# A change to a kernel

A Trainium2 kernel in raw Bass. Each change is traced through the code before it is run; then its result is given, and at the end why.

## The inputs

From the reference program:

~~~python
D_MODEL = 1024
BATCH = 1
SEQ = 512
DEPTH = 2
N_A = (DEPTH + 1) // 2
N_B = DEPTH - N_A
GLA_HEADS = 4
QK_DIM = D_MODEL // 2
V_DIM = D_MODEL
DK = QK_DIM // GLA_HEADS
DV = V_DIM // GLA_HEADS
GATE_RANK = 16
GATE_NORMALIZER = 16.0
CHUNK = 64
A_IN_DIM = 2 * QK_DIM + V_DIM + GATE_RANK + V_DIM
SB_HEADS = 16
SB_HEAD_DIM = D_MODEL // SB_HEADS
SB_DIM = SB_HEADS * SB_HEAD_DIM
Q_BLOCK = 128
N_GROUPS = 4
EXPERTS_PER_GROUP = 4
N_EXPERTS = N_GROUPS * EXPERTS_PER_GROUP
TOP_K = 2
D_EXPERT = D_MODEL // 2
RMS_EPS = 1e-6
kernel_name = "yoco_gla_stickbreaking_hmoe"
_drawn_inputs = setup_inputs
def setup_inputs(seed: int = 0) -> dict:
    key = jax.random.key(seed)
    ks = iter(jax.random.split(key, 32))
    f32 = jnp.float32
    def nrm(shape, scale):
        return jax.random.normal(next(ks), shape, f32) * scale
    def gain(shape):
        return 1.0 + 0.01 * jax.random.normal(next(ks), shape, f32)
    D = D_MODEL
    return {
        "x": jax.random.normal(next(ks), (BATCH, SEQ, D), f32),
        "a_norm": gain((N_A, D)),
        "a_w_in": nrm((N_A, D, A_IN_DIM), D ** -0.5),
        "a_w_gk2": nrm((N_A, GATE_RANK, QK_DIM), GATE_RANK ** -0.5),
        "a_b_gk2": nrm((N_A, QK_DIM), 0.01),
        "a_o_norm": gain((N_A, DV)),
        "a_w_out": nrm((N_A, V_DIM, D), V_DIM ** -0.5),
        "kv_norm": gain((D,)),
        "w_kv": nrm((D, 2 * SB_DIM), D ** -0.5),
        "b_norm": gain((N_B, D)),
        "b_w_q": nrm((N_B, D, SB_DIM), D ** -0.5),
        "b_w_out": nrm((N_B, SB_DIM, D), SB_DIM ** -0.5),
        "m_norm": gain((DEPTH, D)),
        "m_w_group": nrm((DEPTH, D, N_GROUPS), D ** -0.5),
        "m_b_group": nrm((DEPTH, N_GROUPS), 0.01),
        "m_w_expert": nrm((DEPTH, D, N_EXPERTS), D ** -0.5),
        "m_b_expert": nrm((DEPTH, N_EXPERTS), 0.01),
        "m_w_gate": nrm((DEPTH, N_EXPERTS, D, D_EXPERT), D ** -0.5),
        "m_w_up": nrm((DEPTH, N_EXPERTS, D, D_EXPERT), D ** -0.5),
        "m_w_down": nrm((DEPTH, N_EXPERTS, D_EXPERT, D), D_EXPERT ** -0.5),
        "final_norm": gain((D,)),
    }
def setup_inputs(seed=0):
    import zlib
    import numpy as np
    out = dict(_drawn_inputs(seed))
    spreads = {}
    factors = {'a_b_gk2': 3.748,
     'kv_norm': 4.57,
     'b_norm': 7.94,
     'm_b_group': 2.79,
     'm_b_expert': 3.998,
     'final_norm': 5.898}
    for name, (base, spread) in spreads.items():
        noise = np.random.default_rng([zlib.crc32(name.encode()), seed]).standard_normal(out[name].shape)
        drawn = base * np.exp(spread * noise) if base else spread * noise
        out[name] = __import__('jax').numpy.asarray(drawn.astype(out[name].dtype))
    for name, factor in factors.items():
        out[name] = (out[name] * factor).astype(out[name].dtype)
    return out
~~~

## The kernel

This version passes the check below. Parts that the changes do not touch are left out, as marked.

~~~python
from contextlib import ExitStack
import concourse.bass as bass
import numpy as np
from concourse import mybir
F32 = mybir.dt.float32
F32R = mybir.dt.float32r
BF16 = mybir.dt.bfloat16
I32 = mybir.dt.int32
U32 = mybir.dt.uint32
ALU = mybir.AluOpType
ACT = mybir.ActivationFunctionType
AX = mybir.AxisListType
P = 128
D = 1024
T = 512
NT = T // P
KT = D // P
# ... lines 18 to 24 left out
NCH = T // CHUNK
SH, SD = 16, 64
PAIRS = SH // 2
ZW = [T - P * i for i in range(NT)]
ZA, ZB, ZG = slice(0, 2 * T), slice(2 * T, 3 * T), slice(3 * T, 5 * T)
ZPARTS = [ZA, ZB, ZG]
ZC = 5 * T // 2
# ... lines 32 to 42 left out
STEPS_OVER = (T - 1) // CAP
XG = 4
STEPS = 4
BK = 4
BN = 512
# ... lines 48 to 62 left out
def trunk(nc, x, a_norm, a_w_in, a_w_gk2, a_b_gk2, a_o_norm, a_w_out, kv_norm, w_kv, b_norm, b_w_q,
          b_w_out, m_norm, m_w_group, m_b_group, m_w_expert, m_b_expert, m_w_gate, m_w_up, m_w_down,
          final_norm, out):
    with ExitStack() as ctx:
# ... lines 67 to 70 left out
        rows = nc.dram_tensor("normed_rows", [T, D], F32).ap()
# ... lines 72 to 76 left out
        xn = sb("xn", [P, NT, D])
        with nc.sbuf_tensor("xT_f", [P, 4, BW], F32) as xT_f:
            pass
        xT_hi = sb("xT_hi", [P, KT, T], F32R)
        xT_lo = sb("xT_lo", [P, KT, T], F32R)
# ... lines 82 to 92 left out
        with nc.sbuf_tensor("pad_r", [P, 14336 + DV], F32R) as pad_r:
# ... lines 94 to 96 left out
        pad = sb("pad", [P, 14336 + DV])
# ... lines 98 to 101 left out
        before = sb("before", [P, P], BF16)
# ... lines 103 to 122 left out
        over = sb("over", [1, MAX_OVER + 1], I32)
        def region(start, width):
            return pad[:, start:start + width]
        raw_slots = [raw[:, s, :] for s in range(RAW)]
        hi_slots, lo_slots = ([w[:, s, :] for s in range(SPLIT)] for w in (w_hi, w_lo))
        pair_slots = [t[:, 2 * n:2 * n + 2, :] for t in (raw, w_f, xT_f) for n in range(2)]
        pair_slots.append(xn[:, :, :].rearrange("p (b i) n -> p b (i n)", b=2))
        for layer in range(LAYERS):
            hi_slots.append(pad_r[:, 4096 * layer:4096 * layer + BW])
            lo_slots.append(pad_r[:, 4096 * layer + BW:4096 * layer + 2 * BW])
        qT = region(0, 2048).rearrange("p (h t) -> p h t", h=GH)
        kT = region(2048, 2048).rearrange("p (h t) -> p h t", h=GH)
        kinv = region(4096, 2048).rearrange("p (h t) -> p h t", h=GH)
        gate = region(6144, 2048).rearrange("p (h t) -> p h t", h=GH)
        lrT = pad[0:RANK, 4096:4096 + T]
        wgk2 = pad[0:RANK, 4096 + T:4096 + 2 * T]
        v = region(8192, 4096).rearrange("p (i n) -> p i n", i=NT)
        states = [region(n, 1024).rearrange("p (h e) -> p h e", h=GH) for n in (12288, 13312, 2048, 3072)]
        reset = region(12288, T)
        onorm = region(14336, DV)
        sg = raw[:, 2:4, :].rearrange("p s n -> p (s n)").rearrange("p (i n) -> p i n", i=NT)
        cum = xn[:, 0:2, :].rearrange("p a (b t) -> p (a b) t", b=2)
        kT1 = region(0, 4096).rearrange("p (q t) -> p q t", q=KT)
        qT1 = region(4096, 4096).rearrange("p (q t) -> p q t", q=KT)
# ... lines 147 to 152 stand in the diff
        xg = pad[0:CAP, 3072:3072 + D]
        sil2, hid2, y2 = region(4096, 3 * P), region(4608, 3 * P), region(5120, 6 * P)
        xe = [s_f[:, ZC * n:ZC * n + KT * CAP].rearrange("p (k c) -> p k c", k=KT) for n in range(2)]
        he = [s_f[:, n:n + BK * CAP].rearrange("p (k c) -> p k c", k=BK) for n in (ZC + KT * CAP, KT * CAP)]
        sil = pad[0:CAP, 4096:4096 + F]
        hid = pad[0:CAP, 4608:4608 + F]
        y_sb = pad[0:CAP, 8192:8192 + D]
        over_raw = region(9728, BW)
        last_rows = pad[0:CAP, 11776:11776 + T]
        ht_over = [pad_r[:, 12288 + n * BK * CAP:12288 + (n + 1) * BK * CAP].rearrange("p (k c) -> p k c", k=BK) for n in (0, 1)]
        y_rows = [xn[:, i, :] for i in range(NT)] + [region(D * i, D) for i in range(NT)]
        rstd_row = region(12800, T)
        xg_hi, xg_lo = (t[:, 0:KT * CAP].rearrange("p (k c) -> p k c", k=KT) for t in (s_hi, s_lo))
        lr_hi, lr_lo = (t[:, 0:KT * RANK].rearrange("p (k c) -> p k c", k=KT) for t in (s_hi, s_lo))
        diag = region(13312 + P, NT * P).rearrange("p (i t) -> p i t", i=NT)
        gain_rows = pad[0:5 * KT, 13312:13312 + P]
        free = [6144]
        def scratch(*shape):
            n = int(np.prod(shape))
            free[0] += n
            t = region(free[0] - n, n)
# ... lines 174 to 176 left out
        lg = region(13312, NT * NR).rearrange("p (i e) -> p i e", i=NT)
        beats = region(13312 + NT * NR, 4 * NT * NR)
# ... lines 179 to 199 left out
        hT = [region(9216 + D * n, D) for n in range(2)]
# ... lines 201 to 214 left out
        A = sems("gains_loaded small_loaded hi_done act_chain ssq_done rs_first xT_hi_done panel_out lr_hi_done first_hi bc_out "
                 "gate_ln gate_exp ktok_out half_squared o_squared xn_scaled router_exp z_exp z_ln "
                 "weights_done oT_hi_done hT_out router_loaded rows_stored")
        V = sems("lo_done first_lo dve_chain gains_out qk_out lr_ready ms_ready diag_ready xn_ready xT_lo_done h_half gates_in "
                 "gate_abs gate_cum q_dec k_inv gate_toend k_toend att_out state_done og_ready r_ready hT_half "
                 "group_diff second_diff sel_ready places_ready tokens_ready quads_ready pos_ready last_list combined rstd_ready z_abs L_done L_lo_done oT_lo_done")
        M = sems("gains_tr bc_done blk_used xT_tr lr_done gates_done ktok_tr att_done upd_done inter_done out_half hT_tr logits_done "
                 "ranks_done lists_done last_tr last_done z_half za_done zb_done zg_done sums_done av_done")
        G = sems("consts pool_chain masked sg_ready L_hi_done La_lo_done gain_loaded zeroed over_ended")
# ... lines 224 to 226 left out
        E = expert_sems("first", "x_loaded1 x_loaded2 x_loaded3 x_in h_in")
# ... lines 228 to 237 left out
        ve, se, te, ge = nc.vector, nc.scalar, nc.tensor, nc.gpsimd
# ... lines 239 to 288 left out
        DENSE_LOADS = A_BLOCKS // RAW * 16
        LAST = 4 + E_BLOCKS * (NE - 2)
        Y_STORES = 6
        def out_banks(j, half):
            return ps[:, 4 + 2 * (j % 2) + half, :]
        def h_halves(layer, j, half):
            return 2 * NT * layer + 2 * j + half + 1
        def by_group(t):
            return t.rearrange("p (g c) -> p g c", g=GROUPS)
        def out_halves(layer, j, half):
            at = 2 * half + j if layer == 0 and j < 2 else 2 * j + half
            return 2 * (NT - 1) * layer + at + 1
        def panel_banks(p):
            return slice(4 * (p % 2), 4 * (p % 2) + 4)
        def z_of(q, part):
            first = (0, 1024, 2560)[2 * q % 3] if part == 0 else 2048 if part == 1 else (0, 1024, 2560)[(2 * q + 1) % 3]
            return psf[:, first:first + (T if part == 1 else 2 * T)]
        def block_of(part, r, i):
            first = {0: T * r, 1: T * r, 2: 2 * P * r, 3: T * r + 3 * P}[i]
            return slice(first, first + ZW[i])
# ... lines 309 to 314 stand in the diff
            return psf[:, 2048 + 1024 * (i % 2):3072 + 1024 * (i % 2)]
        COMBINE = [(i, k) for i in range(NT) for k in range(2)]
        def added(layer, i, k):
            return 3 * (NT * layer + i) + k + 1
        def last_banks(layer, i):
            first = D * i if layer else D * min(i, 1)
            return psf[:, first:first + D]
        XT = [0, NT, None, 2 * NT]
        def tile_banks(turn, i):
            first = D * (i % 2) + (0 if turn == 1 else 2048)
            return psf[:, first:first + D]
        def tile_of(t, i):
            return t[:, :, P * i:P * (i + 1)]
        def wait_h(eng, event, i):
            if event == 0:
                eng.wait_ge(x_loaded[i], 16)
            else:
                eng.wait_ge(V["combined"], added(event // 2 - 1, i, 2))
        def over_loop(eng, layer, tile):
            eng.wait_ge(V["pos_ready"], layer + 1)
            n = eng.value_load(over[0:1, MAX_OVER:MAX_OVER + 1], min_val=0, max_val=MAX_OVER)
            with eng.If(n > 0):
# ... lines 337 to 341 left out
        def _(sp):
# ... lines 343 to 402 left out
            for i in range(NT):
# ... lines 404 to 407 left out
                sp.dma_start(out[0, i * P:(i + 1) * P, :], xn[:, i, :]).then_inc(out_stored, 16)
            sp.wait_ge(out_stored, 16 * NT)
        @block.scalar
        def _(act):
            def split(c):
                act.wait_ge(*raw_of(c))
                if used_before_split(c):
                    act.wait_ge(M["blk_used"], used_before_split(c))
                hi, raw_block = hi_slots[split_slot(c)], raw_slots[raw_slot(c)]
                if gain_of(c) is None:
                    se.copy(hi, raw_block).then_inc(A["hi_done"], 1)
                    return
                for kk in range(BK):
                    n, cols = KT * gain_of(c) + BK * (c % 2) + kk, slice(BN * kk, BN * (kk + 1))
                    ins = se.activation(hi[:, cols], raw_block[:, cols], ACT.Copy, scale=gainT[:, n:n + 1])
                    if c == 0 and kk < BK - 1:
                        ins.then_inc(A["first_hi"], 1)
                ins.then_inc(A["hi_done"], 1)
# ... lines 426 to 439 left out
            def rsqrt_first(first, last):
                norms[0] += 1
                act.wait_ge(V["ms_ready"], norms[0])
                se.activation(y1[:, first:last], ms[:, first:last], ACT.Ln).then_inc(A["act_chain"], 1)
                act.wait_ge(A["act_chain"], norms[0])
                se.activation(y0[:, first:last], y1[:, first:last], ACT.Exp, scale=-0.5).then_inc(A["rs_first"], 1)
            def out_tiles(layer):
                def squares(j, first, last, n):
                    act.wait_ge(V["h_half"], h_halves(layer, j, last // BN - 1))
                    se.activation(xn[:, j, first:last], h[:, j, first:last], ACT.Square,
# ... lines 450 to 455 left out
                def rows_out(j):
                    act.dma_start(rows[j * P:(j + 1) * P, :], xn[:, j, :]).then_inc(A["rows_stored"], 16)
# ... lines 458 to 470 left out
                se.activation(xn[:, j, :], xn[:, j, :], ACT.Copy, scale=rstd[:, j:NT]).then_inc(A["xn_scaled"], 1)
# ... lines 472 to 474 left out
                se.activation(gd, gd, ACT.Exp).then_inc(A["router_exp"], 1)
                act.wait_ge(V["second_diff"], layer + 1)
                se.activation(ex, dd, ACT.Exp).then_inc(A["router_exp"], 1)
            def squares_of(event, i):
                wait_h(act, event, i)
                junk = {0: xn[:, i, :], 2: y_rows[2 * i], 4: region(4096 + D * i, D)}[event]
                se.activation(junk, h[:, i, :], ACT.Square, accum_out=ss[:, i:i + 1]).then_inc(A["ssq_done"], 1)
            def norm_squares(event, first=0, last=NT):
                for i in range(first, last):
                    squares_of(event, i)
                rsqrt_first(first, last)
# ... lines 486 to 488 left out
            def rstd_row_out(event):
                act.wait_ge(M["bc_done"], event // 2 + 1)
                se.activation(rstd_row, ps[:, 6, :], ACT.Copy, scale=-1.0).then_inc(A["bc_out"], 1)
            def panel_out_tokens(p, last_block, dst, func=ACT.Copy):
                act.wait_ge(M["blk_used"], last_block + 1)
                for i in range(NT):
                    ins = se.activation(dst[:, i, :], ps[:, 4 * (p % 2) + i, :], func, scale=rstd[:, i:i + 1])
# ... lines 496 to 515 left out
            se.activation(cum, cum, ACT.Exp, scale=-1.0).then_inc(A["gate_ln"], 1)
            act.wait_ge(A["gate_ln"], 1)
            se.activation(cum, cum, ACT.Ln, bias=1.0).then_inc(A["gate_ln"], 1)
            split(4)
            act.wait_ge(V["gate_cum"], GH)
            se.activation(gate, cum, ACT.Exp, scale=1.0 / GATE_NORM).then_inc(A["gate_exp"], 1)
            se.activation(kinv, cum, ACT.Exp, scale=-1.0 / GATE_NORM).then_inc(A["gate_exp"], 1)
            split(5)
            act.wait_ge(V["gate_toend"], 1)
            se.activation(gate, gate, ACT.Exp, scale=1.0 / GATE_NORM).then_inc(A["gate_exp"], 1)
# ... lines 526 to 538 left out
            def o_squares(i):
                act.wait_ge(M["inter_done"], 2 * i + 1)
                o = o_of(i)
                if i < NT - 1:
                    se.copy(xn[:, i, :], o)
# ... lines 544 to 583 left out
            def y_out_of_parts(i, used, g=0, stored=None):
                act.wait_ge(M["blk_used"], number(used, g))
                if stored is not None:
# ... lines 587 to 590 left out
            def experts(layer):
# ... lines 592 to 622 left out
                    y_out(S, j)
                over_loop(act, layer, tile)
                if layer + 1 < LAYERS:
                    split((layer + 1) * L_BLOCKS)
                    split((layer + 1) * L_BLOCKS + 1)
                act.wait_ge(M["blk_used"], B + NE * E_BLOCKS)
                act.wait_ge(G["over_ended"], layer + 1)
                y_out(E, I + NE - 1)
            out_tiles(0)
            experts(0)
            B = L_BLOCKS
            se.preload_act_table_set(LN_EXP)
            split(B + 2)
            for i in range(NT):
                tile_hi(3, i)
                squares_of(2, i)
            rsqrt_first(0, NT)
            rstd_row_out(2)
            split(B + 3)
            panel_out_tokens(8, B + 1, v[:, :, 0:BN])
# ... lines 643 to 656 stand in the diff
                act.wait_ge(M["sums_done"], 3 * q + (2, 1, 3)[part])
                se.activation(wt[:, ZPARTS[part]], z_of(q, part), ACT.Exp).then_inc(A["weights_done"], 1)
            def oT_hi(q):
                act.wait_ge(M["av_done"], q + 1)
                se.copy(xT_hi[:, q, :], ps[:, 7, :]).then_inc(A["oT_hi_done"], 1)
# ... lines 662 to 667 stand in the diff
                    z_exp(q + 1, 0)
                    z_ln(q + 1, 0)
                weights(q, 1)
                weights(q, 0)
                if q:
                    oT_hi(q - 1)
                weights(q, 2)
                if more:
                    for part in (1, 2):
                        z_exp(q + 1, part)
                        z_ln(q + 1, part)
            oT_hi(PAIRS - 1)
            split(B + 14)
            split(B + 15)
            out_tiles(1)
            experts(1)
            se.preload_act_table_set(LN_EXP)
            norm_squares(4, 0, 2)
            norm_squares(4, 2, NT)
            act.wait_ge(V["rstd_ready"], LAYERS + 2)
            act.wait_ge(V["xn_ready"], NT * LAYERS + 2)
            se.activation(xn[:, 2, :], xn[:, 2, :], ACT.Copy, scale=rstd[:, 2:3]).then_inc(A["xn_scaled"], 1)
        @block.vector
        def _(dve):
            link = Chain(dve, V["dve_chain"])
            def split(c):
                if c:
                    dve.wait_ge(A["hi_done"], splits(c))
                lo, hi, raw_block = lo_slots[split_slot(c)], hi_slots[split_slot(c)], raw_slots[raw_slot(c)]
                if gain_of(c) is None:
                    ve.tensor_tensor(lo, raw_block, hi, ALU.subtract).then_inc(V["lo_done"], 1)
                    return
                for kk in range(BK):
                    n, cols = KT * gain_of(c) + BK * (c % 2) + kk, slice(BN * kk, BN * (kk + 1))
                    if c == 0:
                        dve.wait_ge(*((A["first_hi"], kk + 1) if kk < BK - 1 else (A["hi_done"], 1)))
                    ins = ve.scalar_tensor_tensor(lo[:, cols], raw_block[:, cols], gainT[:, n:n + 1], hi[:, cols],
                                                  ALU.mult, ALU.subtract)
                    if c == 0 and kk < BK - 1:
                        ins.then_inc(V["first_lo"], 1)
                ins.then_inc(V["lo_done"], 1)
            norms = [0]
            def refine(first, last, final=0):
                norms[0] += 1
                dve.wait_ge(A["rs_first"], norms[0])
                a, b, m, o = (t[:, first:last] for t in (y0, y1, ms, rstd))
# ... lines 714 to 721 left out
            def mean_square(event, first, last):
                dve.wait_ge(A["ssq_done"], NT * (event // 2) + last)
                ve.tensor_scalar(ms[:, first:last], ss[:, first:last], 1.0 / D, EPS, ALU.mult, ALU.add).then_inc(V["ms_ready"], 1)
# ... lines 725 to 730 left out
            def normed(use, tiles=range(NT)):
                dve.wait_ge(G["gain_loaded"], 16 * (use + 1))
                for i in tiles:
                    ve.scalar_tensor_tensor(xn[:, i, :], h[:, i, :], rstd[:, i:i + 1], gain[:, :],
                                            ALU.mult, ALU.mult).then_inc(V["xn_ready"], 1)
            def tile_lo(turn, i):
                dve.wait_ge(A["xT_hi_done"], XT[turn] + i + 1)
                ve.tensor_tensor(tile_of(xT_lo, i), tile_banks(turn, i).rearrange("p (k t) -> p k t", k=KT), tile_of(xT_hi, i),
                                 ALU.subtract).then_inc(V["xT_lo_done"], 1)
            def panel_out_features(p, last_block, dst, scale=1.0):
                dve.wait_ge(M["blk_used"], last_block + 1)
                dve.wait_ge(A["bc_out"], 1 if p < 8 else 2)
                ve.scalar_tensor_tensor(dst, ps[:, panel_banks(p), :], scale,
                                        rstd_row.unsqueeze(1).broadcast_to([P, NT, T]),
                                        ALU.mult, ALU.mult).then_inc(V["qk_out"], 1)
# ... lines 746 to 750 left out
            def out_tiles(layer):
# ... lines 752 to 764 left out
                def times_gain(half):
                    cols = slice(half * BN, (half + 1) * BN)
                    return ve.tensor_tensor(xn[:, j, cols], h[:, j, cols], gain[:, cols], ALU.mult)
# ... lines 768 to 802 left out
            ve.tensor_tensor(lr_lo, lr_raw[:, :, :], lr_hi, ALU.subtract).then_inc(V["lr_ready"], 1)
# ... lines 804 to 818 left out
            link(ve.scalar_tensor_tensor(gate, gate, 0.0, cum, ALU.min, ALU.subtract))
# ... lines 820 to 822 left out
            panel_out_features(2, 3, qT, DK ** -0.5)
            dve.wait_ge(A["gate_exp"], 1)
            dve.wait_ge(V["qk_out"], 1)
# ... lines 826 to 831 left out
            ve.tensor_tensor(gate_c, cum_c[:, :, CHUNK - 1:CHUNK].broadcast_to([P, GH * NCH, CHUNK]), cum_c,
                             ALU.subtract).then_inc(V["gate_toend"], 1)
# ... lines 834 to 836 left out
            panel_out_features(3, 5, kT)
            dve.wait_ge(V["qk_out"], 2)
# ... lines 839 to 870 left out
            def gated(i):
                refine(GH * i, GH * (i + 1))
                dve.wait_ge(G["sg_ready"], 1)
                for j in range(GH):
                    o = xn[:, i, DV * j:DV * (j + 1)]
# ... lines 876 to 900 left out
            def x_lo(S, i):
                for f in (0, 1):
                    dve.wait_ge(S["x_hi"], 2 * i + (f + 1))
                    ve.tensor_tensor(xg_lo[:, 4 * f:4 * f + 4, :],
                                     ps[:, 4 + f, 0:4 * CAP].rearrange("p (k c) -> p k c", k=4),
                                     xg_hi[:, 4 * f:4 * f + 4, :], ALU.subtract).then_inc(S["x_lo"], 1)
# ... lines 907 to 935 left out
            def h_lo(S, i, out, hi):
                dve.wait_ge(S["h_hi"], i + 1)
                ve.tensor_tensor(out, ps[:, 6, 0:BK * CAP].rearrange("p (k c) -> p k c", k=BK), hi,
                                 ALU.subtract).then_inc(S["h_lo"], 1)
            def experts(layer):
# ... lines 941 to 944 left out
                def step(i, s, turn, n, between=lambda: None, behind=lambda: None):
                    if s is not None:
# ... lines 947 to 963 left out
                def tile(j):
                    dve.wait_ge(S["turn"], j + 1)
                    x_lo(S, j)
                    for b in range(6):
                        dve.wait_ge(W["hi"], 6 * j + (b + 1))
                        ve.tensor_tensor(lo_slots[b % SPLIT], over_raw, hi_slots[b % SPLIT],
                                         ALU.subtract).then_inc(W["lo"], 1)
# ... lines 971 to 983 left out
            def tokens_in(bank, first, width):
                link(ve.tensor_copy(token_f[:, 0:width], ps[0:CAP, bank, width:2 * width]))
                tt(token[:, first:first + width], ps[0:CAP, bank, 0:width], token_f[:, 0:width], ALU.add).then_inc(V["tokens_ready"], 1)
# ... lines 987 to 991 left out
            def router(layer):
# ... lines 993 to 1000 left out
                link(tt(margin, row_sum, col_sum, ALU.subtract))
# ... lines 1002 to 1024 left out
                tt(gd, lg[:, :, 0:NG], over4(gm, NG), ALU.subtract).then_inc(V["group_diff"], 1)
                link(red(m12.rearrange("p k i -> p (k i)"), mm, AX.X, ALU.add))
                tt(dd, m12[:, 1, :], m12[:, 0, :], ALU.subtract).then_inc(V["second_diff"], 1)
                dve.wait_ge(M["lists_done"], 3 * layer + 1)
                tokens_in(4, 0, NE)
            def overflow_places(layer):
# ... lines 1031 to 1041 left out
                link(tt(ovbase, ovend, ovn, ALU.subtract),
# ... lines 1043 to 1047 left out
                link(stt(base_k, base_k, float(NE - 1), e_k, ALU.add, ALU.subtract))
# ... lines 1049 to 1092 left out
            B = L_BLOCKS
            combine(0, 0)
            combine(0, 1, (0, 1))
            tile_lo(3, 0)
            combine(0, 1, (2,))
            combine(0, 2)
            tile_lo(3, 1)
            combine(0, 3)
            for i in (2, 3):
                tile_lo(3, i)
            split(B + 2)
            norm_scale(2)
            diagonals()
            for n in range(3, 8):
                split(B + n)
            panel_out_features(10, B + 5, kT1[:, 0:4, :])
            split(B + 8)
            split(B + 9)
            panel_out_features(11, B + 7, kT1[:, 4:8, :])
            split(B + 10)
# ... lines 1113 to 1132 stand in the diff
            def late_parts(q):
                z_abs(q, 1)
# ... lines 1135 to 1144 stand in the diff
                    z_abs(q + 1, 0)
                log_om(q, 2)
                L_lo_part(q, 2)
                if q + 1 < PAIRS:
                    log_om(q + 1, 0)
                if q:
                    oT_lo(q - 1)
                if q + 1 < PAIRS:
                    late_parts(q + 1)
            oT_lo(PAIRS - 1)
            split(B + 14)
            split(B + 15)
            out_tiles(1)
            router(1)
            experts(1)
            def final_rows(i, factor=True):
                if factor:
                    normed(2, [i])
                else:
                    ve.tensor_tensor(xn[:, i, :], h[:, i, :], gain[:, :], ALU.mult).then_inc(V["xn_ready"], 1)
# ... lines 1165 to 1178 left out
        def _(pe):
# ... lines 1180 to 1196 left out
            def dense_first(p, c, turn, event, first, between, between_half, behind=lambda i: None):
# ... lines 1198 to 1204 left out
                    for kk in range(BK):
                        k, s = BK * n + kk, split_slot(c + n)
                        if by_quarters:
                            pe.wait_ge(*((V["first_lo"], kk + 1) if kk < BK - 1 else (V["lo_done"], 1)))
                        part, wide = slice(P * j, P * (j + 1)), slice(BN * kk, BN * (kk + 1))
                        ins = three(ps[:, 4 * (p % 2) + j, :], xT_hi[:, k, part], xT_lo[:, k, part],
                                    hi_slots[s][:, wide], lo_slots[s][:, wide], start=k == 0, stop=k == KT - 1)
                    if j == NT - 1:
                        ins.then_inc(M["blk_used"], 1)
                transposed_tile(turn, event, 0)
                first()
                for j in range(NT):
                    if j == NT - 1:
                        pe.wait_ge(V["xT_lo_done"], XT[turn] + NT)
                        between()
                    half(j, 0)
                    if j < NT - 1:
                        transposed_tile(turn, event, j + 1)
                        behind(j + 1)
# ... lines 1224 to 1231 stand in the diff
                        for j in range(4):
                            part = slice(P * j, P * (j + 1))
                            wide = slice(BN * kk, BN * (kk + 1))
                            cols = slice(BN * kk + P * j, BN * kk + P * (j + 1))
                            o = ps[:, 4 * (p % 2) + j, :]
                            s = split_slot(c + n)
                            if feature_major:
                                ops = hi_slots[s][:, cols], lo_slots[s][:, cols], xT_hi[:, k, :], xT_lo[:, k, :]
                            else:
                                ops = xT_hi[:, k, part], xT_lo[:, k, part], hi_slots[s][:, wide], lo_slots[s][:, wide]
                            ins = three(o, *ops, start=k == 0, stop=k == KT - 1)
                    ins.then_inc(M["blk_used"], 1)
            def gains_transposed():
                pe.wait_ge(A["gains_loaded"], 16 * 5)
                te.transpose(ps[:, 7, 0:5 * KT], gain_rows, ident[0:5 * KT, 0:5 * KT]).then_inc(M["gains_tr"], 1)
            pe.wait_ge(G["consts"], 1)
            def gate_input(k):
                if k == 0:
                    pe.wait_ge(V["lr_ready"], 2)
# ... lines 1251 to 1257 left out
            def token_factors():
                pe.wait_ge(G["consts"], 2)
# ... lines 1260 to 1266 left out
            dense(2, 2, True)
            pe.wait_ge(V["gates_in"], GH)
            dense(3, 4, True)
            pe.wait_ge(V["qk_out"], 1)
            dense(4, 6, False)
            pe.wait_ge(V["qk_out"], 2)
            dense(5, 8, False)
            pe.wait_ge(A["panel_out"], 2)
            dense(6, 10, False)
# ... lines 1276 to 1307 left out
            def within(i):
                if i == 0:
                    pe.wait_ge(V["att_out"], NT + 1)
                pe.wait_ge(G["masked"], 2 * i + 2)
# ... lines 1312 to 1326 left out
            def og_transposed(i):
# ... lines 1328 to 1330 left out
                for k in range(KT):
                    ins = te.transpose(tile_banks(1, i)[:, P * k:P * (k + 1)], xn[:, i, P * k:P * (k + 1)], ident[:, :])
# ... lines 1333 to 1452 left out
            def experts(layer):
# ... lines 1454 to 1463 left out
                def up(i, p, m, g=0, reuse=True):
# ... lines 1465 to 1467 left out
                    for kind in (0, 1):
                        for n in (0, 1):
# ... lines 1470 to 1474 left out
                            def w_block(k, parts, part):
                                first = BN * (k % BK)
                                return w[:, :, first + BN // parts * part:first + BN // parts * (part + 1)]
# ... lines 1478 to 1480 left out
                def down(i, p, m, g=0):
# ... lines 1482 to 1488 left out
                    def w_block(k, parts, part):
                        first = D * (k % 2) + D // parts * part
                        return w[:, k // 2, first:first + D // parts]
# ... lines 1492 to 1494 left out
                def down_by_token(i, p):
# ... lines 1496 to 1499 left out
                    for k in range(BK):
                        for n in range(2):
                            first = D * (k % 2) + BN * n
                            ins = te.matmul(ps[0:CAP, 2 + n, :], he[1][:, k, :], w[:, k // 2, first:first + BN],
# ... lines 1504 to 1575 left out
                o = ps[:, 5, NE * NT:NE * (NT + 1)]
                for j in range(NT):
                    ins = te.matmul(o, ones_b[:, :], sel_b[:, j, :], start=j == 0, stop=j == NT - 1)
                ins.then_inc(M["ranks_done"], 1)
                kept_warm(1)
                lists(2 * layer + 1, 4, NE)
            out_proj(0)
            router(0)
            experts(0)
            B = L_BLOCKS
            def last_behind(i):
                if i + 1 < NT:
                    last_to_tokens(0, (i + 1,))
            last_to_tokens(0, (0, 1))
            dense_first(8, B, 3, 2, lambda: None, lambda: None, lambda: rstd_row_sums(2), last_behind)
            pe.wait_ge(A["bc_out"], 2)
            dense(9, B + 2, False)
            pe.wait_ge(A["panel_out"], 5)
            dense(10, B + 4, True)
            pe.wait_ge(A["panel_out"], 6)
# ... lines 1596 to 1603 stand in the diff
                return te.matmul(z_of(q, part)[:, a + first:a + min(last, ZW[i])], kT1[rows, q, P * i:P * (i + 1)],
                                 qT1[rows, q, P * i + first:min(P * i + last, T)], start=start, stop=True,
                                 skip_group_check=True)
            def mask(q, i, r):
                a = block_of(PART_OF[i], r, i).start
                return te.matmul(z_of(q, PART_OF[i])[:, a:a + P], ident_b[:, :], neg_mask[:, :], start=False, stop=True,
                                 skip_group_check=True)
            def early_scores(q):
                if q >= 2:
                    pe.wait_ge(A["weights_done"], 3 * (q - 2) + 3)
                score(q, 0, 1)
                score(q, 1, 1)
                score(q, 0, 3, start=False)
                score(q, 1, 3, start=False)
                for i in (1, 3):
                    for r in range(2):
                        ins = mask(q, i, r)
                ins.then_inc(M["za_done"], 1)
            def late_scores(q):
                if q:
                    pe.wait_ge(A["weights_done"], 3 * (q - 1) + 2)
                score(q, 0, 2).then_inc(M["z_half"], 1)
                score(q, 1, 0, 0, 2 * P)
                score(q, 0, 0, 0, 2 * P)
                pe.wait_ge(M["z_half"], q + 1)
                score(q, 1, 2, start=False)
                score(q, 0, 0, 2 * P, T, start=False)
                score(q, 1, 0, 2 * P, T, start=False)
                mask(q, 2, 0)
                mask(q, 2, 1).then_inc(M["zb_done"], 1)
                mask(q, 0, 0)
                mask(q, 0, 1).then_inc(M["zg_done"], 1)
            def add_sums(q, i, j):
                for r in range(2):
                    o = z_of(q, PART_OF[i])[:, block_of(PART_OF[i], r, i)][:, P * (j - i):ZW[i]]
                    for t in (L_hi, L_lo):
                        ins = te.matmul(o, (neg_tri if i == j else neg_one)[:, :],
# ... lines 1641 to 1650 stand in the diff
                add_sums(q, 1, 2).then_inc(M["sums_done"], 1)
                pe.wait_ge(V["L_done"], unit(q, 2))
                for j in (1, 3, 2):
                    add_sums(q, 0, j)
                pe.wait_ge(V["L_lo_done"], 2 * q + 2)
                add_sums(q, 0, 0).then_inc(M["sums_done"], 1)
            def values(q):
                pe.wait_ge(A["weights_done"], 3 * q + 3)
                if q:
                    pe.wait_ge(V["oT_lo_done"], q)
                for j in range(NT):
                    for r in range(2):
                        at = ZPARTS[PART_OF[j]].start + block_of(PART_OF[j], r, j).start
# ... lines 1664 to 1676 stand in the diff
                if q + 2 < PAIRS:
                    early_scores(q + 2)
            out_proj(1)
            router(1)
            experts(1)
            last_to_tokens(1, range(NT))
        @block.gpsimd
        def _(pool):
            link = Chain(pool, G["pool_chain"])
            gains = [m_norm[0], m_norm[1], final_norm]
            def load_gain(use):
                if use:
                    pool.wait_ge(V["xn_ready"], NT * use)
                pool.dma_start(gain[:, :], gains[use].partition_broadcast(P)).then_inc(G["gain_loaded"], 16)
            def select(dst, src, op, fill, step, channel, base=0):
                return ge.affine_select(out=dst, in_=src, compare_op=op, fill=fill, base=base,
                                        pattern=[[step, dst.shape[-1]]], channel_multiplier=channel)
            link(ge.memset(ident[:, :], 0.0))
            select(ident[:, :], ident[:, :], ALU.not_equal, 1.0, -1, 1).then_inc(G["consts"], 1)
            ge.memset(neg_one[:, :].bitcast(F32), -1.0)
            ge.memset(zeros[:, :], 0.0)
            for t, val in ((ident_b, 0.0), (neg_mask, 0.0), (before, 1.0), (ones_b, 1.0), (one16, 1.0)):
                ge.memset(t[:, :], val)
            ge.memset(neg_tri[:, :].bitcast(F32), -1.0)
            ge.memset(parity[:, :], 0.0)
            link(ge.memset(reset, 1.0))
            link(ge.memset(parity[0:SD, 0:1], 1.0))
            link(ge.memset(parity[SD:P, 1:2], 1.0))
# ... lines 1705 to 1708 left out
            ge.memset(reset.rearrange("p (c t) -> p c t", t=CHUNK)[:, :, 0:1], 0.0)
            for t, step, base, channel in ((place[:, 0, :], -1, 0, 0), (place[:, 1, :], -1, 1, 0), (caps[:, :], CAP, CAP, 0),
                                           (index[:, :], 1, 0, 0), (token_id[:, 0, :], 0, 0, 1),
                                           (token_id[:, 1, 0:NT], P, 0, 0), (token_id[:, 1, NT:2 * NT], P, 0, 0)):
                last = ge.iota(t, pattern=[[step, t.shape[-1]]], base=base, channel_multiplier=channel,
                               allow_small_or_imprecise_dtypes=True)
            last.then_inc(G["consts"], 1)
# ... lines 1716 to 1718 left out
            with pool.Fori(0, MAX_OVER + 1) as i:
                pool.dma_start(table[bass.ds((i + NE - 1) * CAP, CAP), :].rearrange("p (r n) -> p r n", n=256),
                               zero_row).then_inc(G["zeroed"], 16)
            for i in range(NT):
                pool.wait_ge(V["att_out"], i + 1 + i // 2)
                att = kinv[:, i, :].rearrange("p (a q) -> p a q", q=P)
                ge.affine_select(out=att, in_=att, compare_op=ALU.is_ge, fill=0.0, base=0,
                                 pattern=[[0, GH], [1, P]], channel_multiplier=-1).then_inc(G["masked"], 1)
                pool.wait_ge(G["masked"], 2 * i + 1)
                ge.memset(att[0:CHUNK, :, CHUNK:P], 0.0).then_inc(G["masked"], 1)
            pool.wait_ge(A["panel_out"], 4)
            sg3 = sg.rearrange("p i (j e) -> p (i j) e", e=DV)
            ge.tensor_tensor(sg3, sg3, onorm.unsqueeze(1).broadcast_to([P, NT * GH, DV]), ALU.mult).then_inc(G["sg_ready"], 1)
            def experts(layer):
# ... lines 1733 to 1741 left out
                def column_copy(S, tile, slot):
                    ge.tensor_copy(token_now[:, slot:slot + 1], token[:, bass.ds(tile, 1)]).then_inc(S["column"], 1)
# ... lines 1744 to 1770 left out
                pool.wait_ge(G["zeroed"], 16 * (MAX_OVER + 1))
                S = O[layer]
                def tile(j):
                    column_copy(S, j + NE, 0)
                    pool.wait_ge(S["column"], j + 1)
                    pool.sem_inc(S["column_seen"], 1)
                    gather(S, token_now[:, 0:1])
                    pool.wait_ge(S["y_out"], j + 1)
                    pool.sem_inc(S["out_seen"], 1)
                    store(S, (j + NE) * CAP)
                    pool.wait_ge(S["y_stored"], 16 * j + 16)
                    pool.sem_inc(S["turn"], 1)
                pool.sem_inc(S["turn"], 1)
                over_loop(pool, layer, tile)
                pool.sem_inc(G["over_ended"], 1)
                for n, (i, k) in enumerate(COMBINE):
                    pool.indirect_dma_start(out=y_rows[n], out_offset=None, in_=table,
                                            in_offset=bass.IndirectOffsetOnAxis(ap=pos[:, k, i:i + 1], axis=0)).then_inc(E[f"x_loaded{i}"], 16)
            experts(0)
            def L_hi_part(q, part):
                pool.wait_ge(V["L_done"], unit(q, part))
# ... lines 1792 to 1801 stand in the diff
                L_hi_part(q, 0)
                La_lo_part(q)
                L_hi_part(q, 1)
            L_hi_part(PAIRS - 1, 2)
            pool.wait_ge(V["L_lo_done"], 2 * PAIRS)
            load_gain(1)
            experts(1)
_INS = ["x", "a_norm", "a_w_in", "a_w_gk2", "a_b_gk2", "a_o_norm", "a_w_out", "kv_norm", "w_kv", "b_norm",
        "b_w_q", "b_w_out", "m_norm", "m_w_group", "m_b_group", "m_w_expert", "m_b_expert", "m_w_gate",
        "m_w_up", "m_w_down", "final_norm"]
def kernel(**inputs):
    import numpy as np
    import concourse.bacc as bacc
    from concourse.bass_utils import run_bass_kernel_spmd
    nc = bacc.Bacc("TRN2", target_bir_lowering=False, num_devices=1)
    arrays, args = {}, []
    for name in _INS:
        a = np.ascontiguousarray(inputs[name])
        arrays[f"in_{name}"] = a
        args.append(nc.dram_tensor(f"in_{name}", a.shape, mybir.dt.from_np(a.dtype), kind="ExternalInput").ap())
    args.append(nc.dram_tensor("out_h", [1, T, D], F32, kind="ExternalOutput").ap())
    trunk(nc, *args)
    return run_bass_kernel_spmd(nc, [arrays], core_ids=[0]).results[0]["out_h"]
~~~

## The check

Each version is built for the chip and then run in the instruction-level simulator with its race detector on. The run must end, and the outputs must be finite and agree with the reference within bounds. A version can fail by a data race, a semaphore race, a deadlock, NaN or inf, wrong values, a read of memory that it has not written, or a refusal by the build. The simulator fills memory that was never written with NaN and refuses most reads of bytes that still belong to an earlier tile. The race detector takes semaphore waits and drains, with what follows from them, as order. Queue order serves between TensorE's matmuls and transposes, except in the row-tile case below; on another engine it does not order a compute instruction's write after an earlier compute instruction's read, whatever the distance. It also counts as data races, when nothing orders them, two engines on one PSUM bank and 32-partition quadrant, reads included; two matmuls from different row tiles of one tiling mode into one bank and quadrant; and two Pool instructions in which different Q7 cores both read or both write the same 16 partitions, the cores being counted from each operand's start partition. A wait on an engine's compute instruction covers its earlier compute instructions. Most reads of SBUF or PSUM bytes last written under another tensor's name are refused, padding included.

## Change 1, to the kernel above

~~~diff
--- before.py
+++ after.py
@@ -147,6 +147,7 @@
         rawf = raw[:, 0:2, :].rearrange("p s n -> p (s n)")
         wt = rawf[:, 0:5 * T]
         zt = [rawf[:, 5 * T:7 * T], rawf[:, 7 * T:8 * T], gain[:, :]]
+        zt_first = region(12288 + 2 * T, 2 * T)
         L_hi = [pad_r[:, 12288:12288 + 4 * T], s_hi[:, 0:T], xn_r[:, 4 * T:6 * T]]
         L_lo = [xn_r[:, 0:4 * T], s_lo[:, 0:T], xn_r[:, 6 * T:8 * T]]
         xq = region(0, XG * 3 * P * 2).rearrange("p (b n) -> p b n", b=XG)
@@ -309,6 +310,8 @@
         PART_OF = [2, 0, 1, 0]
         def unit(q, part):
             return 3 * q + part + 1
+        def zt_of(q, part):
+            return zt_first if (q, part) == (0, 0) else zt[part]
         def L_of(t, q, part):
             return t[0][:, 2 * T * (q % 2):2 * T * (q % 2) + 2 * T] if part == 0 else t[part]
         def o_of(i):
@@ -643,14 +646,14 @@
             split(B + 4)
             split(B + 5)
             panel_out_tokens(9, B + 3, v[:, :, BN:2 * BN])
-            for n in range(6, 14):
+            for n in range(6, 13):
                 split(B + n)
             def z_exp(q, part):
                 act.wait_ge(V["z_abs"], unit(q, part))
-                se.activation(zt[part], zt[part], ACT.Exp, scale=-1.0).then_inc(A["z_exp"], 1)
+                se.activation(zt_of(q, part), zt_of(q, part), ACT.Exp, scale=-1.0).then_inc(A["z_exp"], 1)
             def z_ln(q, part):
                 act.wait_ge(A["z_exp"], unit(q, part))
-                se.activation(zt[part], zt[part], ACT.Ln, bias=1.0).then_inc(A["z_ln"], 1)
+                se.activation(zt_of(q, part), zt_of(q, part), ACT.Ln, bias=1.0).then_inc(A["z_ln"], 1)
             def weights(q, part):
                 if part == 1 and q:
                     act.wait_ge(M["av_done"], q)
@@ -662,6 +665,8 @@
             for part in range(3):
                 z_exp(0, part)
                 z_ln(0, part)
+                if part == 0:
+                    split(B + 13)
             for q in range(PAIRS):
                 more = q + 1 < PAIRS
                 if more:
@@ -1113,20 +1118,18 @@
             split(B + 11)
             panel_out_features(12, B + 9, qT1[:, 0:4, :], SD ** -0.5)
             split(B + 12)
-            panel_out_features(13, B + 11, qT1[:, 4:8, :], SD ** -0.5)
-            split(B + 13)
             def z_abs(q, part):
                 dve.wait_ge(M[("za_done", "zb_done", "zg_done")[part]], q + 1)
                 if q:
                     dve.wait_ge(*((G["La_lo_done"], q), (V["L_lo_done"], 2 * q - 1), (V["L_lo_done"], 2 * q))[part])
-                ve.tensor_scalar(zt[part].bitcast(I32), z_of(q, part).bitcast(I32), 0x7FFFFFFF, None,
+                ve.tensor_scalar(zt_of(q, part).bitcast(I32), z_of(q, part).bitcast(I32), 0x7FFFFFFF, None,
                                  ALU.bitwise_and).then_inc(V["z_abs"], 1)
             def log_om(q, part):
                 dve.wait_ge(A["z_ln"], unit(q, part))
-                ve.scalar_tensor_tensor(zt[part], z_of(q, part), 0.0, zt[part], ALU.max, ALU.add).then_inc(V["L_done"], 1)
+                ve.scalar_tensor_tensor(zt_of(q, part), z_of(q, part), 0.0, zt_of(q, part), ALU.max, ALU.add).then_inc(V["L_done"], 1)
             def L_lo_part(q, part):
                 dve.wait_ge(G["L_hi_done"], unit(q, part))
-                ve.tensor_tensor(L_of(L_lo, q, part), zt[part], L_of(L_hi, q, part), ALU.subtract).then_inc(V["L_lo_done"], 1)
+                ve.tensor_tensor(L_of(L_lo, q, part), zt_of(q, part), L_of(L_hi, q, part), ALU.subtract).then_inc(V["L_lo_done"], 1)
             def oT_lo(q):
                 dve.wait_ge(A["oT_hi_done"], q + 1)
                 ve.tensor_tensor(xT_lo[:, q, :], ps[:, 7, :], xT_hi[:, q, :], ALU.subtract).then_inc(V["oT_lo_done"], 1)
@@ -1135,10 +1138,12 @@
                 z_abs(q, 2)
                 log_om(q, 1)
                 L_lo_part(q, 1)
+            z_abs(0, 0)
+            log_om(0, 0)
+            panel_out_features(13, B + 11, qT1[:, 4:8, :], SD ** -0.5)
+            split(B + 13)
             router_weights(1)
             dve.wait_ge(V["lo_done"], splits(B + 13))
-            z_abs(0, 0)
-            log_om(0, 0)
             late_parts(0)
             for q in range(PAIRS):
                 if q + 1 < PAIRS:
@@ -1224,8 +1229,10 @@
                     else:
                         between_half()
                     half(j, 1)
-            def dense(p, c, feature_major):
+            def dense(p, c, feature_major, middle=lambda: None):
                 for n in (0, 1):
+                    if n:
+                        middle()
                     pe.wait_ge(V["lo_done"], splits(c + n))
                     for kk in range(BK):
                         k = BK * n + kk
@@ -1596,8 +1603,6 @@
             dense(11, B + 6, True)
             pe.wait_ge(V["qk_out"], 3)
             dense(12, B + 8, True)
-            pe.wait_ge(V["qk_out"], 4)
-            dense(13, B + 10, True)
             def score(q, r, i, first=0, last=T, start=True):
                 rows, part = slice(SD * r, SD * (r + 1)), PART_OF[i]
                 a = block_of(part, r, i).start
@@ -1641,10 +1646,11 @@
                                         L_of(t, q, PART_OF[j])[:, block_of(PART_OF[j], r, j)],
                                         start=False, stop=True, skip_group_check=True)
                 return ins
-            def sums(q):
+            def early_sums(q):
                 pe.wait_ge(G["La_lo_done"], q + 1)
                 for i, j in ((1, 1), (3, 3), (1, 3)):
                     add_sums(q, i, j)
+            def late_sums(q):
                 pe.wait_ge(V["L_lo_done"], 2 * q + 1)
                 add_sums(q, 2, 2)
                 add_sums(q, 2, 3).then_inc(M["sums_done"], 1)
@@ -1664,13 +1670,19 @@
                         ins = te.matmul(ps[SD * r:SD * (r + 1), 7, P * j:T], v[:, j, P * q + SD * r:P * q + SD * (r + 1)],
                                         wt[:, at:at + ZW[j]], start=j == 0, stop=j == NT - 1, skip_group_check=True)
                 ins.then_inc(M["av_done"], 1)
-            pe.wait_ge(V["qk_out"], 5)
-            early_scores(0)
+            def first_scores():
+                pe.wait_ge(V["qk_out"], 5)
+                early_scores(0)
+            pe.wait_ge(V["qk_out"], 4)
+            dense(13, B + 10, True, first_scores)
+            early_sums(0)
             pe.wait_ge(V["qk_out"], 6)
             late_scores(0)
             early_scores(1)
             for q in range(PAIRS):
-                sums(q)
+                if q:
+                    early_sums(q)
+                late_sums(q)
                 if q + 1 < PAIRS:
                     late_scores(q + 1)
                 values(q)
@@ -1792,10 +1804,10 @@
                 pairs_done = q if part == 1 else q if part == 2 else q - 1
                 if pairs_done > 0:
                     pool.wait_ge(M["sums_done"], 3 * pairs_done)
-                ge.tensor_copy(L_of(L_hi, q, part), zt[part]).then_inc(G["L_hi_done"], 1)
+                ge.tensor_copy(L_of(L_hi, q, part), zt_of(q, part)).then_inc(G["L_hi_done"], 1)
             def La_lo_part(q):
                 pool.wait_ge(G["L_hi_done"], unit(q, 0))
-                ge.tensor_tensor(L_of(L_lo, q, 0), zt[0], L_of(L_hi, q, 0), ALU.subtract).then_inc(G["La_lo_done"], 1)
+                ge.tensor_tensor(L_of(L_lo, q, 0), zt_of(q, 0), L_of(L_hi, q, 0), ALU.subtract).then_inc(G["La_lo_done"], 1)
             for q in range(PAIRS):
                 if q:
                     L_hi_part(q - 1, 2)
~~~

### Trace

1. The hunks in order.
   - `zt_first = region(12288 + 2 * T, 2 * T)`: a new view, `pad` columns 13312..14336.
   - `zt_of(q, part)`: `zt_first` only for (0, 0), otherwise `zt[part]`.
   - Scalar: `split(B + 13)` moves from the `range(6, 14)` loop to after `z_ln(0, 0)`. `z_exp` and `z_ln` use `zt_of`.
   - Vector: `panel_out_features(13, ...)` and `split(B + 13)` move behind `z_abs(0, 0)` and `log_om(0, 0)`.
   - Tensor: `dense` gains `middle`. `dense(13, ...)` runs `first_scores` between its halves. `sums` splits into `early_sums` and `late_sums`, and `early_sums(0)` comes before the wait `V["qk_out"] >= 6`.
   - Pool: `L_hi_part` and `La_lo_part` read `zt_of`.

2. Why the new buffer exists. `zt[0]` is `rawf[:, 5 * T:7 * T]`, columns 2560..3584 of raw slots 0 and 1. Those slots can still hold raw weight blocks until `split(B + 13)` has run, so the first part 0 needs another home. Parts 1 and 2 of pair 0 stay in `zt`. `late_parts(0)` stands after `dve.wait_ge(V["lo_done"], splits(B + 13))`, so their writes still follow the last raw read on Vector. `wt` overlays the same slots, and `weights(0, 1)` waits `sums_done`, which comes from `late_sums`, later still. This place closes.

3. PSUM for the early scores. `z_of(0, 0)` starts at `(0, 1024, 2560)[0]` = 0 and is 1024 wide, so banks 0 and 1. `dense(13)` writes `ps[:, 4 * (13 % 2) + j]`, banks 4 to 7. Panel 12 left banks 0 to 3, read by `panel_out_features(12)`. The `qk_out` increments are panels 2, 3, 10, 11, 12, 13, numbered 1 to 6. `first_scores` waits 5, which covers panel 12's read and the `qT1[:, 0:4]` that pair 0 needs. `late_scores(0)` writes banks 2 and onward, and still waits 6. No bank is shared while in use.

4. Is there a cycle of waits?
   - PE does half 0 of `dense(13)` after `lo_done >= splits(B + 10)`, waits `qk_out` 5, then raises `za_done` to 1.
   - Vector runs `split(B + 10)`, `split(B + 11)`, panel 12 and `split(B + 12)`. It then does `z_abs(0, 0)`.
   - Scalar has run splits up to `B + 12` and does `z_exp` and `z_ln`, then `split(B + 13)`.
   - Vector does `log_om(0, 0)`, then waits `blk_used >= B + 12` for panel 13.
   - PE's half 1 needs only `splits(B + 11)`, already given. Panel 13 completes, and Vector goes on to `split(B + 13)`.
   - `early_sums(0)` waits `La_lo_done >= 1`, which depends on Pool and `L_done >= 1` alone.
   
   The printed waits contain no cycle.

5. Contents and lifetime of columns 13312..14336. `diag` is `region(13312 + P, NT * P)`, 13440..13952; it feeds the row factors, which reach `rstd_row` through `bc_out`, and panel 10's read already waited `bc_out` 2. The `L_hi` slot for odd pairs, `pad_r[:, 13312:14336]`, is the same memory. Can `L_hi_part(1, 0)` overwrite `zt_first` while `La_lo_part(0)` reads it? It waits `L_done >= 4`, from `log_om(1, 0)`. That follows `z_ln(1, 0)`, which follows `z_abs(1, 0)`, which waits `G["La_lo_done"] >= 1`. The write is ordered behind the read. `z_abs(0, 0)` writes all 1024 columns before `z_exp(0, 0)` reads them, both under the name `pad`.

6. The other half of that region. `L_hi[0]` is `pad_r[:, 12288:12288 + 4 * T]`. For pair 0, `L_of` gives columns 12288..13312. `rstd_row = region(12800, T)` is columns 12800..13312 of `pad`, and `pad_r` is the F32R alias at the same place (line 92 opens it as a temporary before `pad` takes the same shape; the lines between are left out, but the reuse of names follows the `xT_f` pattern). So the pair 0 `L_hi` lies over the whole of `rstd_row`.

7. Who still reads `rstd_row`? `panel_out_features(p, ...)` takes `rstd_row.unsqueeze(1).broadcast_to([P, NT, T])` as its second tensor. The last such read is for panel 13. Before the change it stood on the Vector queue ahead of `log_om(0, 0)`, so Pool's wait `V["L_done"] >= unit(0, 0)` = 1 also covered that read. After the change the Vector order is `z_abs(0, 0)`, `log_om(0, 0)` (raises `L_done` to 1), then `panel_out_features(13, ...)`.

8. Is there another wait that holds Pool back? For (0, 0), `L_hi_part` waits `L_done >= 1`; `pairs_done` is `q - 1` = -1, so there is no `sums_done` wait. In the loop `if q:` skips `L_hi_part(-1, 2)`. So `ge.tensor_copy(L_of(L_hi, 0, 0), zt_of(0, 0))` may start at once. In the other direction, Vector's panel 13 waits only `blk_used >= B + 12` and `bc_out >= 2`. `blk_used` comes from `dense(13)` half 1, which does not wait for Pool; `early_sums(0)`, which does, stands after it. Neither order is established: Pool's write and Vector's read of 12800..13312 are unordered.

9. Which way it falls. After `za_done` PE has 4 × 4 groups of `three`, at least 48 matmuls of 512 columns, roughly 10 µs at the Trainium skill's warm TensorE gap of about 216 ns. The score path is two Vector passes and two Scalar passes of 1024 columns, each a little over 1 µs, then the Pool copy. Pool therefore probably writes first, and panel 13 would be multiplied by log values instead of `-rstd`. That read would also meet bytes last written as `pad_r`. On any timing, the conflict itself is present.

10. Remaining places. `La_lo_part(0)` writes `xn_r[:, 0:2 * T]`, after Pool's own `L_hi_done` wait; the last rows in `xn` were consumed by the layer's transposes before panel 8 finished. `early_sums(0)` writes banks 0 and 1 after `log_om(0, 0)` has read them, through `L_done`, `L_hi_done` and `La_lo_done`. Operands of the changed instructions are SBUF on Pool, and PSUM only on Vector and TensorE, so they are legal.

11. Forecast. The certain fault is the unordered pair in step 8: Pool's `L_hi` write over `rstd_row` against Vector's panel 13 read. It needs no special schedule. A refused read of renamed bytes (step 9) depends on Pool landing first, and wrong values would come after that. The change moved zt out of the way of the raw slot but released `L_hi` before `rstd_row` was finished. A data race is expected.

Verdict before the run: it fails with a data race (chance of passing: 4 in 100).

### Result

The version failed with a data race.

~~~text
RaceCondition: Single-core race (core 0)
READ(pad) without proper synchronization with prior op WRITE(pad_r) which is Pool instruction #197, but this READ is only synchronized with Pool instructions through #52.
Prior Instruction I-7803 :  PL TensorCopy wait:S[L_done]>=1 out=[dt.float32r@pad_r_set+12288:[[14592, 128], [1, 1024]]] in=[dt.float32@pad_set+13312:[[14592, 128], [1, 1024]]]  update:S[L_hi_done]++1
Current Instruction I-2307 : DVE TensorScalarPtr wait:S[bc_out]>=2 out=[dt.float32@pad_set+6144:[[14592, 128], [1, 2048]]] in=[dt.float32@ps_set+2048:[[4096, 128], [1, 2048]], 0.125, dt.float32@pad_set+12800:[[14592, 128], [0, 4], [1, 512]]] op0=AluOpType.mult reverse0=False op1=AluOpType.mult reverse1=False apply_transpose=False is_tensor_scalar_addr=False is_scalar_tensor_tensor=True is_tensor_tensor_scan=False negate_second_output=False  update:S[qk_out]++1
~~~

## Trying a fix

Step 8 found this: Pool #197 writes pad_r 12288..13312 on L_done>=1 over rstd_row, which DVE I-2307, panel 13, reads at pad 12800. Pool needs the sixth qk_out; waiting there keeps log_om(0, 0) early, unlike reordering Vector.

~~~diff
--- before.py
+++ after.py
@@ -1802,4 +1802,6 @@
             def L_hi_part(q, part):
                 pool.wait_ge(V["L_done"], unit(q, part))
+                if (q, part) == (0, 0):
+                    pool.wait_ge(V["qk_out"], 6)
                 pairs_done = q if part == 1 else q if part == 2 else q - 1
                 if pairs_done > 0:
~~~

The sixth qk_out comes from panel 13, so its read of rstd_row ends before Pool writes. Panel 13 needs dense(13), whose second half waits for nothing from Pool, and early_sums(0) stands behind it, so no cycle forms. The remaining risk is router_weights(1), whose lines are left out: it now follows log_om(0, 0) and might use bytes that zt_first, L_hi or L_lo cover. Chance of passing: 82 in 100.

The patched version passed the check.

The pass confirms that waiting for the sixth `qk_out` closes the race without a cycle, and `router_weights(1)`, whose lines are left out, raised no second fault in the simulator; the patched version was not run on a chip. This cures the fault. It gives up the overlap of Pool's pair-0 copy, and so of `early_sums(0)`, with panel 13. Putting panel 13 between `z_abs(0, 0)` and `log_om(0, 0)` is another place, untested.

## Why change 1 failed

The deciding rule is the check's: between two engines, only waits and drains, with what follows from them, order accesses. Before the change, panel 13 stood ahead of `log_om(0, 0)` on Vector, so Pool's wait for the first `L_done` also covered the read of `rstd_row`.

A chip would be harmed too: whenever Pool lands first, panel 13 multiplies by `L_hi` values, and the engines run unsynchronized except through semaphores. Not run on a chip.

The trace in hindsight. The forecast of a data race was right, and steps 6 to 8 decided it.

One detail is wrong: step 6 says that line 92 opens `pad_r`, but the omission marks around it make that line 93.

Step 6 took the `pad`/`pad_r` aliasing from left-out lines; the message settles it by pairing the two names. Step 9's "at least 48 matmuls" rests on the left-out `three`, and its timing is an estimate, though the message does place Pool's write earlier. Its "instead of `-rstd`" is unsupported as well: `rstd_row_out` multiplies `ps[:, 6, :]` by -1.0, and the lines that fill that bank are left out, so the sign of `rstd_row` is not printed.

Step 10's "consumed by the layer's transposes" is a guess about left-out lines, and the printed ones point elsewhere: `y_rows` puts gathered expert rows in `xn`, and `squares_of(2, 0)` then writes its squares over `xn[:, 0, :]`. The patched version still writes `xn_r[:, 0:2 * T]` in `La_lo_part(0)`, and the simulator reports no conflict there.

The pass also bears out step 4's absence of a cycle: the reordered waits are kept, with one wait added on Pool.

To carry over. When a producer such as `log_om(0, 0)` is moved ahead of another instruction on its engine, list what its semaphore used to cover, and check whether the waiter, or work ordered only through it, writes bytes that the overtaken instruction reads or writes, or reads bytes that it writes, through aliased buffers as well, or, on another engine, reads or writes a PSUM bank and 32-partition quadrant that the overtaken instruction reads or writes. Where it does, that order has to come from another wait or an explicit drain, with what follows from them (between TensorE's matmuls and transposes queue order serves, except in the row-tile case), or the overlap has to be removed.
